# A change to a kernel

A Trainium2 kernel in raw Bass. Each change is traced through the code before it is run; then its result is given, and at the end why.

## The inputs

From the reference program:

~~~python
D_MODEL = 1024
BATCH = 1
SEQ = 256
DEPTH = 1
HG_HEADS = 4
HG_HEAD_K = 128
HG_HEAD_V = 128
HG_KEY = HG_HEADS * HG_HEAD_K
HG_VAL = HG_HEADS * HG_HEAD_V
GLA_HEADS = 4
GLA_HEAD_K = 64
GLA_HEAD_V = 128
GLA_KEY = GLA_HEADS * GLA_HEAD_K
GLA_VAL = GLA_HEADS * GLA_HEAD_V
GLA_GATE_RANK = 16
GLA_GATE_NORMALIZER = 16.0
MIX_WIDTH = HG_VAL + GLA_VAL
IN_SPLITS = (HG_KEY, HG_KEY, HG_VAL, HG_VAL, GLA_KEY, GLA_KEY, GLA_VAL, GLA_GATE_RANK, GLA_VAL)
IN_WIDTH = sum(IN_SPLITS)
CHUNK = 64
PEER_HEADS = 8
PEER_N_KEYS = 128
PEER_N_EXPERTS = PEER_N_KEYS * PEER_N_KEYS
PEER_QUERY_DIM = 256
PEER_HALF = PEER_QUERY_DIM // 2
PEER_TOPK = 16
PEER_BLOCK = 128
EPS = 1e-6
N_BRANCH = 4
BRANCH_W = D_MODEL // 2
DN_HEADS = 4
DN_DK = BRANCH_W // DN_HEADS
DN_DV = BRANCH_W // DN_HEADS
DN_CHUNK = 64
CONV_W = 4
GM_GROUPS = 4
GM_CH = BRANCH_W // GM_GROUPS
GM_CHUNK = 128
SW_HEADS = 8
SW_KV_HEADS = 2
SW_HD = BRANCH_W // SW_HEADS
SW_WINDOW = 128
SW_BLOCK = 128
MEM_LEN = 256
def setup_inputs(seed=0):
    out = dict(first_inputs(seed))
    for name, value in second_inputs(seed + 1).items():
        if name != "x":
            out[name + "_2"] = value
    return out
def setup_inputs(seed=0):
    import zlib
    import numpy as np
    out = dict(_drawn_inputs(seed))
    spreads = {}
    factors = {'hg_lower_logits': 4.292,
     'hg_norm_g': 3.03,
     'gla_norm_g': 2.877,
     'norm_mem_2': 6.334,
     'sinks_2': 120.897,
     'dn_norm_2': 4.532,
     'gm_norm_2': 8.0,
     'spatial_b_2': 5.462,
     'norm2_g': 2.878}
    for name, (base, spread) in spreads.items():
        noise = np.random.default_rng([zlib.crc32(name.encode()), seed]).standard_normal(out[name].shape)
        drawn = base * np.exp(spread * noise) if base else spread * noise
        out[name] = __import__('jax').numpy.asarray(drawn.astype(out[name].dtype))
    for name, factor in factors.items():
        out[name] = (out[name] * factor).astype(out[name].dtype)
    return out
~~~

## The kernel

This version passes the check below. Parts that the changes do not touch are left out, as marked.

~~~python
import concourse.bass as bass
from concourse import mybir
from contextlib import ExitStack
F32 = mybir.dt.float32
F32R = mybir.dt.float32r
U32 = mybir.dt.uint32
I32 = mybir.dt.int32
U8 = mybir.dt.uint8
ALU = mybir.AluOpType
ACT = mybir.ActivationFunctionType
AX = mybir.AxisListType
P = 128
D = 1024
T = 256
NT = T // P
# ... lines 16 to 22 left out
HEADS1 = 8
NF = 6
LEVELS = 7
# ... lines 26 to 34 left out
GRP = 2 * GT
GBUF = 2
# ... lines 37 to 73 left out
def bcast(ap, dim, n):
    a = ap.unsqueeze(dim)
    shape = list(a.shape)
    shape[dim] = n
    return a.broadcast_to(shape)
def head_rows(h):
    if h < 4:
        return h, slice(0, P)
    g = h - 4
    return 4 + g // 2, slice(64 * (g % 2), 64 * (g % 2) + 64)
PLACE = [0, 1, 4, 5, 2, 6, 3, 7]
def build(nc, t, out):
    ctx = ExitStack()
    with ctx:
        def sb(name, shape, dt=F32):
            return ctx.enter_context(nc.sbuf_tensor(name, shape, dt))
        def sem(name):
            return ctx.enter_context(nc.semaphore(name))
        def lease(*tensors):
            with ExitStack() as own:
                return [own.enter_context(nc.sbuf_tensor(name, shape, dt)) for name, shape, dt in tensors]
# ... lines 95 to 100 left out
        masks = sb("masks", [P, LEVELS + 1, P], U8)
# ... lines 102 to 113 left out
        ps = ctx.enter_context(nc.psum_tensor("ps", [P, 8, TILE], F32))
        C_N1, C_N2, C_PRE, C_MEM, C_LOG, C_BG, C_CONV, C_SB = 0, 8, 16, 24, 32, 40, 42, 90
        def arena(base, width):
            at = [0]
            def take(*shape, dt=F32):
# ... lines 119 to 121 left out
                assert at[0] + n <= width, (at[0], n)
                v = base[:, at[0]:at[0] + n]
                at[0] += n
# ... lines 125 to 141 left out
        sumsq_o = take_small(NT, HEADS1)
        mean_o = take_small(NT, HEADS1)
        rstd_o = take_small(NT, HEADS1)
# ... lines 145 to 154 left out
        qF = take1(NF, T)
        kF = take1(NF, T)
# ... lines 157 to 159 left out
        qd = take1(2, NF, T)
        kd = take1(2, NF, T)
# ... lines 162 to 168 left out
        own = scaled.rearrange("p n (h i) -> p n h i", h=HEADS1)
        cross = take1(HEADS1, P)
# ... lines 171 to 211 left out
        lvl_scores = sem("lvl_scores")
        lvl_kept = sem("lvl_kept")
# ... lines 214 to 259 left out
        tokens_of = ["hi", "gv", "hgate", "ggate", "wo0", "wo1", "dnz", "gmu", "gmv", "gmz", "swz", "xmz"]
        tokens_of += [f"gate{n}{h}" for n in range(NBR) for h in range(2)] + ["out0", "out1"]
        pieces = PIECES
        piece_no = {name: k for k, name in enumerate(pieces)}
        loaded_pieces = [name for name in pieces if name[:2] != "up"]
        load_no = {name: k for k, name in enumerate(loaded_pieces)}
        raw2, hi2, lo2 = (v[:].rearrange("p s a n -> p s (a n)") for v in (raw, hi, lo))
        def piece_slot(name):
            k = piece_no[name]
            return (k if k < NP1 else k - NP1) % 2
        def raw_slot(name):
            k = load_no[name]
            return (k if k < NP1 else k - NP1) % 2
        def piece_loads(name):
            k, s = load_no[name], raw_slot(name)
            return 16 * (k // 2 + 1 if k < NP1 else loads1[s] + (k - NP1) // 2 + 1)
        def raw_piece(name):
            if name[:2] == "up":
                return up_w[int(name[2])][:, :, int(name[3]) * TILE:(int(name[3]) + 1) * TILE]
            return raw2[:, raw_slot(name)]
        def part_of(v, name):
            v = v[:, piece_slot(name)]
            return v.rearrange("p (c n) -> p c n", c=4) if name[:2] == "up" else v
        up_order = [(k % 2, k // 2) for k in range(4)]
        def slot(name):
            return tile_no[name] % RING
        def tile_view(name):
            return ring[:, slot(name), :].rearrange("p (c n) -> p c n", c=KC)
        groups1 = ["hq0", "hq1", "hf0", "hf1", "gqk0", "gqk1", "glow", "hi0", "hi1", "gv0", "gv1",
                   "hgate0", "hgate1", "ggate0", "ggate1",
                   "mk0", "wq00", "wq01", "wq10", "wq11", "wq20", "wq21", "wq30", "wq31", "mk1", "mv0", "mv1"]
        group_no = {g: i for i, g in enumerate(groups1)}
        mem_bank = {"mk0": 2, "mk1": 3, "mv0": 2, "mv1": 3}
        def gbank(g):
            if g in mem_bank:
                return mem_bank[g]
            return int(g[3]) if g[:2] == "wq" else group_no[g] % 4
        def tile_used(name):
            return group_done, group_no[name + "1"] + 1
        takeP = arena(big[:], NKEY * T)
        scaled_p = takeP(NT, D)
        qT = takeP(HP, T)
        ssb = takeP(NT, HP, NKEY)
        srest = takeP(NT, 4, NKEY)
        stop_ = takeP(ROUNDS, 2, NT * 2, TOP)
        sidx = takeP(ROUNDS, 2, NT * 2, TOP, dt=U32)
        sidxf = takeP(ROUNDS, 2, NT * 2, TOP)
        cand = takeP(NT * 2, CAND)
        crest = takeP(NT * 2, CAND)
        best = takeP(NT, PH, TOP)
        pos = takeP(NT, PH, TOP, dt=U32)
        posi = takeP(3, NT, 2 * TOP, dt=U32)
        posf = takeP(3, NT, 2 * TOP)
        place = takeP(2, NT * 2, TOP)
        pick = takeP(2, 2, NT * 2, TOP, TOP)
        chosen = takeP(NT, 3, SLOTS)
        G = big[:].rearrange("p (t j) -> p t j", j=NKEY)
        takeR = arena(ring[:, 1, D:], KC * TILE - D)
        chosenT = takeR(3, T)
        hotA = takeR(GBUF, GRP, NKEY)
        takeR = arena(ring[:, 2, D:], KC * TILE - D)
        hotB = takeR(GBUF, GRP, NKEY)
        dist = takeR(GBUF, NKEY)
# ... lines 323 to 328 stand in the diff
        score_groups = [(r, n, slice(2 * h, 2 * h + 2)) for r in range(BY_HEAD) for h in range(2) for n in range(NT)]
        score_groups += [(r, n, slice(0, 4)) for r in range(BY_HEAD, ROUNDS) for n in range(NT)]
        def scores_until(r, h=1):
            return 4 * r + 2 * h + 2 if r < BY_HEAD else NT * (BY_HEAD + r + 1)
        U, V = 0, 1
        h_raw = raw[:, V].rearrange("p a n -> p (a n)").rearrange("p (b t) -> p b t", t=T)
        h_ahead = [h_first[:, 0], h_first[:, 1], h_keys[:, 0], h_keys[:, 1]] + [h_raw[:, b] for b in range(AHEAD - 4)]
        u_early = [ring[:, 2, 0:D], ring[:, 2, D:2 * D]]
        wh_odd, wl_odd = hi[:, U, 1, 0:T], hi[:, U, 1, T:2 * T]
        wh_third, wl_third = hi[:, U, 1, 2 * T:3 * T], hi[:, U, 1, 3 * T:4 * T]
        last_key = x2[:, 0, 0], x2[:, 1, 0]
        def key_out(j):
            homes = ((wh[:], wl[:]), (wh_odd, wl_odd), (wh_third, wl_third))
            return homes[1 + j % 2] if j < 4 else homes[(j + KEY_SHIFT) % 3 if j < AHEAD - 1 else 0]
        def half_after(k):
            return k - CHUNKS_BEFORE_BUILD
        take2 = arena(big[:], NKEY * T)
        u1 = take2(3108)
        u2 = take2(2048)
        u3 = take2(3072)
        u4 = take2(3072)
        u5 = take2(2048)
        u6 = take2(3072 + 512)
        zdn = take2(NT, TILE)
        gu = take2(NT, TILE)
        swz = take2(NT, TILE)
        xmqT = take2(4, T)
        gv2 = take2(NT, TILE)
        gz = take2(NT, TILE)
        swqT = take2(4, T)
        swkv = take2(TILE)
        prob = take2(3072)
        probT = take2(3072)
        xmz = take2(NT, TILE)
        rows = take2(656)
        window = take2(2, P)
        gm_gain, dn_gain = rows[:, 0:TILE], rows[:, TILE:TILE + P]
        a_log, dt_bias, sinks = rows[:, 640:644], rows[:, 644:648], rows[:, 648:656]
        scaled2 = u1[:, 0:2048].rearrange("p (n d) -> p n d", n=NT)
        convin = u1.rearrange("p (f t) -> p f t", f=3 * DH)
        a1 = arena(u1, 3108)
        LT, AQ, BT = a1(TH, P), a1(TH, P), a1(TH, P)
        norm_f = u2[:, 0:D]
        sqk = u2.rearrange("p (f t) -> p f t", f=2 * DH)
        a2 = arena(u2, 2048)
        X, Z = a2(TH, P), a2(TH, P)
        rep = u3.rearrange("p (a h m) -> p a h m", a=3, h=TH)
        a3 = arena(u3, 3072)
        Y, kbg, vb = a3(TH, P), a3(TH, P), a3(TH, P)
        convT = u4.rearrange("p (f t) -> p f t", f=3 * DH)
        a5 = arena(u5, 2048)
        du, wT, S1 = a5(TH, P), a5(DH, P), a5(DH, P)
        a6 = arena(u6, 3584)
        Dm, brow, qrow, qg = a6(TH, P), a6(TH, P), a6(TH, P), a6(DH, P)
        a3b = arena(brow.rearrange("p h c -> p (h c)"), 1024)
        kdl, vnew = a3b(DH, P), a3b(DH, P)
        ba_hi, ba_lo = (v[:, 0:KC * 2 * DH].rearrange("p (c n) -> p c n", c=KC) for v in (wh, wl))
        mkv = u4[:, 0:2048]
        mkT = mkv[:, 0:1024].rearrange("p (h m) -> p h m", h=XH)
        mv = mkv[:, 1024:2048].rearrange("p (n d) -> p n d", n=NT)
        baT = prob[0:2 * DH, 2048:2048 + T]
        wsT = probT[:, 0:4 * P].rearrange("p (g q) -> p g q", g=4)
        swkT, swv = swkv[:, 0:T], swkv[:, T:2 * T].rearrange("p (n d) -> p n d", n=NT)
# ... lines 392 to 531 left out
        def _(sp):
# ... lines 533 to 536 left out
            def load_piece(k):
# ... lines 538 to 540 left out
                elif k >= 2:
# ... lines 542 to 559 left out
            for k, (name, make) in enumerate(tiles1):
                if k == 0:
                    sp.wait_ge(piece_lo, NP1)
                elif k == 1:
                    sp.wait_ge(wout_done, 4)
                elif k >= RING:
# ... lines 566 to 611 left out
            sp.dma_start(rows, t["rows"].partition_broadcast(P)).then_inc(rows_loaded, 16)
# ... lines 613 to 637 left out
        def _(pool):
# ... lines 639 to 661 left out
            for l in range(LEVELS):
# ... lines 663 to 667 left out
                c = cum.rearrange("p f (b two m) -> p (f b) two m", two=2, m=m)
                d = dec[:, l % 2].rearrange("p f (b two m) -> p (f b) two m", two=2, m=m)
                mid = c[:, :, 0, m - 1:m].broadcast_to([P, NF * T // (2 * m), m])
# ... lines 671 to 675 left out
            pool.wait_ge(lvl_scaled, LEVELS - 1)
            last = cum[:, :, P - 1:P].broadcast_to([P, NF, P])
            pool.tensor_tensor(dec[:, 1, :, 0:P], last, cum[:, :, 0:P], ALU.subtract).then_inc(lvl_exponent, 1)
            for n in range(NT):
                pool.wait_ge(osum_done, n + 1)
                rsqrt(rstd_o[:, n], mean_o[:, n], sumsq_o[:, n], P, mhalf[:, 0:HEADS1]).then_inc(orstd_done, 1)
# ... lines 682 to 698 left out
            for g in range(NG):
                if g >= GBUF:
                    pool.wait_ge(g_mm, 2 * (g - GBUF) + 2)
                for k in range(GRP - POOL_ROWS, GRP):
                    at = slice(g * GRP + k, g * GRP + k + 1)
                    ins = pool.tensor_scalar(hotB[:, g % GBUF, k], iota, chosenT[:, 1, at], chosenT[:, 2, at], ALU.is_equal, ALU.mult)
# ... lines 705 to 707 left out
            for n in range(NT):
                one = slice(n, n + 1)
# ... lines 710 to 727 left out
        def _(act):
# ... lines 729 to 762 left out
            def piece_split_hi(name):
# ... lines 764 to 770 left out
                elif k >= 2:
# ... lines 772 to 792 left out
            for a in range(2):
                out_group(f"hq{a}", feat(qF[:, 2 * a:2 * a + 2]), ACT.Silu)
# ... lines 795 to 798 left out
            out_group("gqk0", feat(qF[:, 4:6]), ACT.Copy, scale=GLA_SCALE)
            split_2nd_after("gqk0")
            out_group("gqk1", feat(kF[:, 4:6]), ACT.Copy)
# ... lines 802 to 828 left out
            for l in range(1, LEVELS):
# ... lines 830 to 844 left out
            act.wait_ge(lvl_exponent, LEVELS + 1)
# ... lines 846 to 850 left out
            act.wait_ge(lvl_scores, 2 * (LEVELS + 1) + 1)
# ... lines 852 to 926 left out
            def hot_row(g):
                act.wait_ge(dist_done, g + 1)
                tok = slice(g * GRP, g * GRP + 1)
                act.activation(hotB[:, g % GBUF, 0], dist[:, g % GBUF], ACT.Relu, scale=minus_w[:, tok], bias=chosenT[:, 2, tok]).then_inc(onehot_by_act, 1)
# ... lines 931 to 1073 left out
            for l in range(1, LEVELS):
# ... lines 1075 to 1084 left out
                if l < LEVELS - 1:
# ... lines 1086 to 1093 left out
            def out_gates(n, h):
                for tau in range(NT):
                    if n >= 2:
                        act.wait_ge(up_out, 4 * (n - 2) + up_order.index((tau, h)) + 1)
                    out2(f"gate{n}{h}{tau}", gsb[:, n % 2, 2 * h + tau], ACT.Sigmoid)
# ... lines 1099 to 1172 left out
        def _(dve):
# ... lines 1174 to 1193 left out
                        ins = dve.tensor_scalar(dst[:, c], src, cols[:, gcol + c:gcol + c + 1], None, ALU.mult)
                    ins.then_inc(actT_done[1], 1)
            def copy_lo_T(rounded_before, gcol, chunks=range(KC)):
                for c in chunks:
                    dve.wait_ge(actT_done[0], rounded_before + 2 * (c // 2) + 2)
                    src = ps[:, 4 + c // 2, (c % 2) * T:(c % 2 + 1) * T]
                    dve.scalar_tensor_tensor(xl[:, c], src, cols[:, gcol + c:gcol + c + 1], xh[:, c].bitcast(F32), ALU.mult, ALU.subtract).then_inc(actT_done[1], 1)
            def copy_lo_tiles(rounded_before, *names):
                for n in range(NT):
                    for half in range(2):
                        dve.wait_ge(actT_done[0], rounded_before + 2 * n + half + 1)
                        cut = (slice(None), slice(4 * half, 4 * half + 4), slice(n * P, (n + 1) * P))
                        dve.tensor_tensor(xl[cut], ps[:, 4 + 2 * n + half, :].rearrange("p (c t) -> p c t", c=4), xh[cut].bitcast(F32), ALU.subtract).then_inc(actT_done[1], 1)
                    if n == 0:
                        piece_split_lo(*names)
            def piece_split_lo(*names):
                for name in names:
                    dve.wait_ge(piece_hi, piece_no[name] + 1)
                    dve.tensor_tensor(part_of(lo2, name), raw_piece(name), part_of(hi2, name).bitcast(F32), ALU.subtract).then_inc(piece_lo, 1)
            dve.wait_ge(hq0a_then_dnq0a_hi, 1)
            dve.tensor_tensor(lo2[:, 0, 0:D], raw2[:, 0, 0:D], hi2[:, 0, 0:D].bitcast(F32), ALU.subtract)
            copy_lo_T(0, C_N1, range(HALF))
            dve.wait_ge(piece_hi, 1)
            dve.tensor_tensor(lo2[:, 0, D:2 * D], raw2[:, 0, D:2 * D], hi2[:, 0, D:2 * D].bitcast(F32), ALU.subtract).then_inc(piece_lo, 1)
            copy_lo_T(0, C_N1, range(HALF, KC))
            piece_split_lo("hq1")
            logit = cols[:, C_LOG:C_LOG + 8].rearrange("p (a f) -> p a f", a=2)
            link(dve.tensor_tensor(lbm, logit[:, 0], logit[:, 1], ALU.max))
            dve.tensor_tensor(lbe, logit, bcast(lbm, 1, 2), ALU.subtract).then_inc(lb_in_then_sum, 1)
            dve.wait_ge(consts_made, 1)
            link(dve.tensor_tensor(xx, xi, xj, ALU.bitwise_xor))
            link(dve.tensor_copy(xf, xx))
            link(dve.tensor_tensor(xf, xf, upper[:], ALU.mult))
            for l in range(LEVELS + 1):
                mark(dve.tensor_scalar(ge[:, l], xf, float(1 << l), None, ALU.is_ge))
            wait_marked()
            dve.tensor_tensor(masks[:, 0:LEVELS], ge[:, 0:LEVELS], ge[:, 1:LEVELS + 1], ALU.subtract)
            dve.tensor_copy(masks[:, LEVELS], ident[:]).then_inc(masks_then_pool_rows_done, 1)
            piece_split_lo("hf0")
            dve.wait_ge(lb_exp_then_rest_out, 1)
            link(dve.tensor_tensor(lbs, lbe[:, 0], lbe[:, 1], ALU.add))
            link(dve.reciprocal(lbr, lbs))
            link(dve.tensor_tensor(lb, lbe[:, 0], lbr, ALU.mult))
            link(dve.tensor_scalar(lb1, lb, -1.0, 1.0, ALU.mult, ALU.add))
            mark(dve.memset(own, 0.0))
            piece_split_lo("hf1")
            mark(dve.memset(qd, 0.0))
            piece_split_lo("gqk0")
            mark(dve.memset(kd, 0.0))
            dve.wait_ge(group_out, group_no["hf1"] + 1)
            for f in range(4):
                mark(dve.tensor_scalar(gF[:, f], gF[:, f], lb1[:, f:f + 1], lb[:, f:f + 1], ALU.mult, ALU.add))
            wait_marked()
            dve.tensor_scalar(kF[:, 0:4], gF[:, 0:4], -1.0, 1.0, ALU.mult, ALU.add).then_inc(fgate_done, 1)
            piece_split_lo("gqk1", "glow", "hi0", "hi1")
            dve.wait_ge(softplus_done, 1)
            link(dve.tensor_scalar(zg, zg, 0.0, 1.0 / GATE_NORM, ALU.min, ALU.mult))
            link(dve.scalar_tensor_tensor(gF[:, 4:6], zabs, -1.0 / GATE_NORM, zg, ALU.mult, ALU.add))
            piece_split_lo("gv0")
            dve.wait_ge(logf_done, 1)
            for f in range(NF):
                for n in range(NT):
# ... lines 1256 to 1280 stand in the diff
                b = l % 2
                dve.wait_ge(lvl_decay, l + 1)
                if l >= 2:
                    dve.wait_ge(lvl_scores, 2 * l)
                half = lambda a: a.rearrange("p f (b two m) -> p (f b) two m", two=2, m=m)
                dve.tensor_tensor(half(qd[:, b])[:, :, 1, :], half(qF)[:, :, 1, :], half(dec[:, b])[:, :, 1, :], ALU.mult)
# ... lines 1287 to 1296 stand in the diff
            dve.wait_ge(group_out, group_no["ggate1"] + 1)
            for n in range(NT):
                for a in range(2):
                    g = gate1[:, n, a * TILE:(a + 1) * TILE].rearrange("p (h v) -> p h v", h=4)
                    mark(dve.tensor_tensor(g, g, bcast(gnorm[:, a], 1, 4), ALU.mult))
            for n in range(NT):
                dve.wait_ge(osq_done, n + 1)
                dve.tensor_reduce(sumsq_o[:, n], sqtmp[:, n].rearrange("p (h v) -> p h v", h=HEADS1), AX.X, ALU.add).then_inc(osum_done, 1)
                if n == 0:
                    piece_split_lo("wo01")
            wait_marked()
            for n in range(NT):
                dve.wait_ge(orstd_done, n + 1)
                for h in range(HEADS1):
                    dve.scalar_tensor_tensor(mixed[:, n, h * P:(h + 1) * P], ps[:, 4 + 2 * n + h // 4, (h % 4) * P:(h % 4 + 1) * P],
                                             rstd_o[:, n, h:h + 1], gate1[:, n, h * P:(h + 1) * P], ALU.mult, ALU.mult).then_inc(mixed_done, 1)
            copy_lo_tiles(8)
            piece_split_lo("wo10", "wo11")
            for k in range(4):
                half, n = k // 2, k % 2
                dve.wait_ge(wout_done, k + 1)
                part = resid[:, n, half * TILE:(half + 1) * TILE]
                dve.tensor_tensor(part, part, ps[:, 4 * half + n, :], ALU.add).then_inc(h_done, 1)
            for n in range(NT):
                dve.wait_ge(rstd_done, 4 + n)
                dve.tensor_scalar(scaled_p[:, n], resid[:, n], rstd_h[:, n:n + 1], None, ALU.mult).then_inc(scaled_done, 1)
            copy_out_T(8, actT, C_N2)
            iota16 = iota[:, 0:TOP]
            def round_picks(r, a):
                for n in range(NT):
                    dst = chosen[:, n, a].rearrange("p (h k) -> p h k", h=PH)[:, 2 * r:2 * r + 2]
                    mark(dve.tensor_reduce(dst, pick[:, r % 2, a, 2 * n:2 * n + 2], AX.X, ALU.add))
            for r in range(ROUNDS):
                halves = [(ssb[:, n, 4 * r + 2 * h + a], srest[:, n, 2 * h + a], stop_[:, r, a, 2 * n + h], sidx[:, r, a, 2 * n + h])
                          for n in range(NT) for h in range(2) for a in range(2)]
                pairs = [(n, 2 * r + h, 2 * n + h) for n in range(NT) for h in range(2)]
                def search(halves):
                    for score, rest, top, index in halves:
                        mark(dve.max(top[:, 0:8], score))
                    wait_marked()
                    for score, rest, top, index in halves:
                        mark(dve.max_index(index[:, 0:8], top[:, 0:8], score))
                        mark(dve.match_replace(rest, top[:, 0:8], score, NEG))
                    wait_marked()
                    for score, rest, top, index in halves:
                        mark(dve.max(top[:, 8:16], rest))
                    wait_marked()
                    for score, rest, top, index in halves:
                        mark(dve.max_index(index[:, 8:16], top[:, 8:16], rest))
                def search_pairs(heads):
                    step = slice(heads[0], None, 2 // len(heads))
                    of = [p for p in pairs if p[2] % 2 in heads]
                    for at, a0, a1, nb in ((0, 0, FULL, TOP), (FULL * TOP, FULL, TOP, 4)):
                        mark(dve.tensor_tensor(cand[:, step, at:at + (a1 - a0) * nb].rearrange("p c (a b) -> p c a b", b=nb),
                                               bcast(stop_[:, r, 0, step, a0:a1], 3, nb), bcast(stop_[:, r, 1, step, 0:nb], 2, a1 - a0), ALU.add))
                    wait_marked()
                    for n, h, k in of:
                        mark(dve.max(best[:, n, h, 0:8], cand[:, k]))
                    wait_marked()
                    for n, h, k in of:
                        mark(dve.max_index(pos[:, n, h, 0:8], best[:, n, h, 0:8], cand[:, k]))
                        mark(dve.match_replace(crest[:, k], best[:, n, h, 0:8], cand[:, k], NEG))
                    wait_marked()
# ... lines 1360 to 1375 left out
                if r == ROUNDS - 1:
                    top1 = einv
                    link(dve.tensor_copy(top1, best[:, :, :, 0]))
                    dve.tensor_tensor(best, best, bcast(top1, 3, TOP), ALU.subtract).then_inc(soft_in, 1)
# ... lines 1380 to 1389 left out
                for k, a in enumerate((1, 0)):
                    if r >= 2:
                        dve.wait_ge(pick_kept, 2 * (r - 2) + k + 1)
                    ins = dve.tensor_tensor(pick[:, r % 2, a], bcast(place[:, a], 3, TOP), bcast(bcast(iota16, 1, TOP), 1, 2 * NT), ALU.is_equal)
# ... lines 1394 to 1403 left out
            for n in range(NT):
                dve.tensor_tensor(chosen[:, n, 2].rearrange("p (h k) -> p h k", h=PH), best[:, n], bcast(einv[:, n], 2, TOP), ALU.mult).then_inc(picks_done, 1)
# ... lines 1406 to 1408 left out
            def onehots(g):
                buf, tok = g % GBUF, slice(g * GRP, (g + 1) * GRP)
                if g >= GBUF:
                    dve.wait_ge(g_mm, 2 * (g - GBUF) + 2)
                dve.tensor_tensor(hotA[:, buf], bcast(iota, 1, GRP), bcast(chosenT[:, 0, tok], 2, NKEY), ALU.is_equal)
                for k in range(1, GRP - POOL_ROWS):
                    at = slice(g * GRP + k, g * GRP + k + 1)
                    ins = dve.tensor_scalar(hotB[:, buf, k], iota, chosenT[:, 1, at], chosenT[:, 2, at], ALU.is_equal, ALU.mult)
# ... lines 1417 to 1423 left out
            def second_key(n, at, par, last=False):
# ... lines 1425 to 1431 left out
                dve.tensor_tensor(act_j, act_j, G[:, :, at].rearrange("p t j -> p (t j)"), ALU.mult).then_inc(prod_done, 1)
# ... lines 1433 to 1468 left out
            for n in (AHEAD, AHEAD + 1):
                second_key(n + 1, slice(n, n + 1), n % 2)
# ... lines 1471 to 1473 left out
            for n in range(NKEY - 2, NKEY):
                second_key(n + 1, slice(n, n + 1), n % 2, last=True)
# ... lines 1476 to 1489 left out
            for n in range(NT):
                one = slice(n, n + 1)
                dve.wait_ge(sumsq_done, 8 + n + 1)
                dve.scalar_tensor_tensor(mean_x[:, one], mean_f[:, one], EPS, meansq_x[:, one], ALU.mult, ALU.add).then_inc(hg_then_mean_done, 1)
            for n in range(NT):
                one = slice(n, n + 1)
# ... lines 1496 to 1509 left out
            for k, name in enumerate(("dnq", "dnk", "dnv")):
                dve.wait_ge(g2_out, g2_no[name + "1"] + 1)
                for tap in reversed(range(CONV)):
                    for f in range(4 * k, 4 * k + 4):
# ... lines 1514 to 1517 left out
                        elif tap:
# ... lines 1519 to 1529 left out
            dve.tensor_tensor(dz, ba[:, :, DH:2 * DH], bcast(dt_bias, 1, NT), ALU.add).then_inc(dz_done, 1)
            dve.wait_ge(dln_done, 1)
            link(dve.scalar_tensor_tensor(dsp, dz, 0.0, dsp, ALU.max, ALU.add))
            dve.scalar_tensor_tensor(dg, dsp, -1.0, bcast(nega, 1, NT), ALU.mult, ALU.mult).then_inc(dg_done, 1)
# ... lines 1534 to 1543 left out
            for a, v in enumerate((dg, brk, rqs)):
                ins = dve.tensor_copy(rep[:, a], bcast(v.rearrange("p n h -> p (n h)"), 2, P))
# ... lines 1546 to 1566 left out
            mark(dve.tensor_tensor(wsT, wsT, bcast(upper[:], 1, 4), ALU.mult))
# ... lines 1568 to 1570 left out
            def head_cols(k):
                return slice((k % DH) * P, (k % DH + 1) * P)
# ... lines 1573 to 1582 left out
            link(dve.tensor_tensor(BT, LT, bcast(masks[:, 0], 1, TH), ALU.mult))
            dve.tensor_tensor(Z, bcast(ident[:], 1, TH), BT, ALU.subtract).then_inc(z0_done, 1)
            def off_diagonal(l):
                dve.tensor_tensor(BT, LT, bcast(masks[:, l], 1, TH), ALU.mult).then_inc(bt_done, 1)
# ... lines 1587 to 1601 left out
            for l in range(1, LEVELS):
                if l < LEVELS - 1:
                    dve.wait_ge(y_mm, NT * l)
                    off_diagonal(l + 1)
                for n in range(NT):
                    part = slice(DH * n, DH * n + DH)
# ... lines 1608 to 1617 left out
            dve.tensor_tensor(AQ, AQ, bcast(upper[:], 1, TH), ALU.mult).then_inc(aq_done, 1)
# ... lines 1619 to 1629 left out
            for n in range(NT):
                zz = zdn[:, n].rearrange("p (h v) -> p h v", h=DH)
                mark(dve.tensor_tensor(zz, zz, bcast(dn_gain, 1, DH), ALU.mult))
# ... lines 1633 to 1648 left out
            for n in range(NT):
# ... lines 1650 to 1655 left out
                for b in range(SH // per):
                    mark(dve.scalar_tensor_tensor(pr[:, per * b:per * b + per], ps[:, banks[b], :].rearrange("p (h j) -> p h j", h=per), SHD ** -0.5,
                                                  bcast(add, 1, per), ALU.mult, ALU.add))
# ... lines 1659 to 1702 left out
            for n in range(NBR):
                if n:
                    piece_split_lo(f"up{n}0", f"up{n}1")
                for k, (tau, half) in enumerate(up_order):
# ... lines 1707 to 1711 left out
                    dve.wait_ge(g2_out, g2_no[f"gate{n}{half}{tau}"] + 1)
                    part_sum = merged[:, tau, half * TILE:(half + 1) * TILE]
                    g = gsb[:, n % 2, 2 * half + tau]
                    if n == 0:
                        dve.tensor_tensor(part_sum, g, ps[:, 4 + k, :], ALU.mult).then_inc(up_out, 1)
                    else:
                        link(dve.tensor_tensor(g, g, ps[:, 4 + k, :], ALU.mult))
                        dve.wait_ge(up_out, 4 * (n - 1) + up_order.index((tau, half)) + 1)
# ... lines 1720 to 1737 left out
        def _(pe):
# ... lines 1739 to 1794 left out
                return ps[:, gbank(g), :]
            def signal_of(name):
                return group_done if piece_no[name] < NP1 else g2_done
            def need_split(name, chunks=KC):
                if name != "hq0":
                    pe.wait_ge(piece_lo, piece_no[name] + 1)
                return tuple(v[:, piece_slot(name)].rearrange("p (c n) -> p c n", c=chunks) for v in (hi2, lo2))
            def three_products(o, cases, fresh=None, chunks=KC):
                for c in range(chunks):
                    if fresh is not None:
                        pe.wait_ge(actT_done[1], fresh + c + 1)
                    for k, (a, b) in enumerate(cases(c)):
                        ins = pe.matmul(o, a, b, start=(c == 0 and k == 0), stop=(c == chunks - 1 and k == 2))
                return ins
            def feature_tile(o, w, f, fresh=None):
                w_hi, w_lo = w
                cut = slice(f * P, (f + 1) * P)
                return three_products(o, lambda c: ((w_hi[:, c, cut], xh[:, c]), (w_hi[:, c, cut], xl[:, c]), (w_lo[:, c, cut], xh[:, c])), fresh)
            def token_tile(o, w, n, cut=slice(0, T)):
                w_hi, w_lo = w
                tok = slice(n * P, (n + 1) * P)
                return three_products(o, lambda c: ((xh[:, c, tok], w_hi[:, c, cut]), (xh[:, c, tok], w_lo[:, c, cut]), (xl[:, c, tok], w_hi[:, c, cut])))
            def feature_piece(name, tile_ready=lambda a: None):
                w = need_split(name)
                o = bank_for(name)
                for a in range(2):
                    tile_ready(a)
                    ins = feature_tile(o[:, a * T:(a + 1) * T], w, a, fresh=FRESH.get(name) if a == 0 else None)
                ins.then_inc(signal_of(name), 1)
            def feature_pieces(name):
                for s in range(2):
                    feature_piece(f"{name}{s}")
            def half_sum(o, name, n):
                w_hi, w_lo = need_split(name, HALF)
                s, tok = int(name[-1]), slice(n * P, (n + 1) * P)
                for c in range(HALF):
                    x_hi, x_lo = xh[:, HALF * s + c, tok], xl[:, HALF * s + c, tok]
                    for k, (a, b) in enumerate(((x_hi, w_hi), (x_hi, w_lo), (x_lo, w_hi))):
                        ins = pe.matmul(o, a, b[:, c], start=(s == 0 and c == 0 and k == 0), stop=(s == 1 and c == HALF - 1 and k == 2))
                return ins
            def token_piece(name, banks, signal, tile_ready=lambda n: None):
                s = int(name[-1])
                for n in range(NT):
                    tile_ready(n)
                    ins = half_sum(banks[n], name, n)
                    if s:
                        ins.then_inc(signal, 1)
                if s == 0:
                    ins.then_inc(half_mm, 1)
            def token_pieces(name):
                banks = [bank_for(f"{name}{n}") for n in range(NT)]
                for s in range(2):
                    token_piece(f"{name}{s}", banks, signal_of(f"{name}0"))
            pe.wait_ge(consts_made, 1)
            transpose_by_tile(scaled, lambda n: pe.wait_ge(scaled_done, n + 1), (20, 0, 15))
            for name in ("hq", "hf", "gqk"):
                feature_pieces(name)
            ins = feature_tile(bank_for("glow")[:, 0:T], need_split("glow"), 0)
            ins.then_inc(group_done, 1)
            pe.wait_ge(group_out, group_no["glow"] + 1)
            for a in range(2):
                if a == 0:
                    pe.wait_ge(params_loaded, 48)
# ... lines 1858 to 1871 stand in the diff
                    for n in range(NT):
                        ins = pe.transpose(ps[:, c // 2, (c % 2) * T + n * P:(c % 2) * T + (n + 1) * P], memtok[:, n, c * P:(c + 1) * P], ident[:])
                    if c % 2:
# ... lines 1875 to 1881 stand in the diff
                    name = LEVEL_PIECES1[l]
                    if name[-1] == "0":
                        banks = [bank_for(f"{name[:-1]}{n}") for n in range(NT)]
                    token_piece(name, banks, group_done)
                if l == LEVELS - 1:
                    pe.wait_ge(group_out, group_no["ggate1"] + 1)
# ... lines 1888 to 1897 stand in the diff
            ins.then_inc(lvl_scores, 1)
            for n in range(NT):
                if n:
                    pe.wait_ge(cross_out, 1)
                for h in range(HEADS1):
                    o = ps[:, 4 + 2 * n + h // 4, (h % 4) * P:(h % 4 + 1) * P]
                    ins = pe.matmul(o, own[:, n, PLACE[h]], vtok[:, n, h * P:(h + 1) * P], start=True, stop=(n == 0))
                    if n:
                        ins = pe.matmul(o, cross[:, PLACE[h]], vtok[:, 0, h * P:(h + 1) * P], start=False, stop=True)
                ins.then_inc(o_done, 1)
            def memory(first, last):
                for k in range(first, last):
                    if k == 0:
                        pe.wait_ge(memT_done, KC)
                    if k < 32 and k % 16 == 0:
                        pe.wait_ge(cols_then_mem_loaded, 64 + k)
                    g, step = (f"mk{k // 16}", k % 16) if k < 32 else (f"mv{(k - 32) // KC}", k % KC)
                    c = step % KC
                    if step == 0:
                        bank_free(g)
                        if g == "mv0":
                            need("mv")
                    if k < 32:
                        a, w = step // KC, (mk_half, mk_rest)[k // 16]
                        ins = pe.matmul(ps[:, gbank(g), a * T:(a + 1) * T], w[c][:, a * P:(a + 1) * P], memT[:, c], start=(c == 0), stop=(c == KC - 1))
                    else:
                        n = (k - 32) // KC
                        ins = pe.matmul(ps[:, gbank(g), :], memT[:, c, n * P:(n + 1) * P], tile_view("mv")[:, c], start=(c == 0), stop=(c == KC - 1))
                    if k in (15, 31, 39, 47):
                        ins.then_inc(group_done, 1)
            memory(0, 9)
            def mixed_ready(n):
                if n:
                    memory(9, 11)
                pe.wait_ge(mixed_done, (n + 1) * HEADS1)
            transpose_to_tiles(mixed, mixed_ready)
            pe.wait_ge(memT_done, KC)
            for half in range(2):
                for piece in range(2):
                    token_piece(f"wo{half}{piece}", [ps[:, 4 * half + n, :] for n in range(NT)], wout_done,
                                lambda n: pe.wait_ge(actT_done[1], 8 + 2 * n + 2))
            pe.wait_ge(actT_done[1], 16 - 4)
            memory(11, 14)
            pe.wait_ge(h_done, 4)
            for n in range(NT):
                pe.wait_ge(scaled_done, 2 + n + 1)
                for c in range(KC):
                    ins = pe.transpose(ps[:, 4 + c // 2, (c % 2) * T + n * P:(c % 2) * T + (n + 1) * P], scaled_p[:, n, c * P:(c + 1) * P], ident[:])
                    if n == NT - 1 and c % 2:
                        ins.then_inc(transposed, 1)
                if n == 0:
                    memory(14, 16)
            memory(16, 19)
            for k in range(2):
                pe.wait_ge(actT_done[k], 16)
            def key_scores(first, last, columns):
                pe.wait_ge(group_out, group_no[columns] + 1)
                for k in range(first, last):
                    r, n, part = score_groups[k]
                    if k >= 4:
                        pe.wait_ge(sub_out, k - 3)
                    for a in range(part.start, part.stop):
                        ins = pe.matmul(ps[:, 4 + k % 4, a * P:(a + 1) * P], qT[:, 4 * r + a, n * P:(n + 1) * P], keysT[:, 4 * r + a], start=True, stop=True)
# ... lines 1961 to 2024 left out
            def v_pass(n, par, first=False, last=False, key=(wh, wl)):
                pe.wait_ge(lo_done[V], n)
                pe.wait_ge(wl_done, n)
                for tau in range(NT):
                    tok = slice(tau * P, (tau + 1) * P)
                    for k, (w, v) in enumerate(((key[0], hi), (key[0], lo), (key[1], hi))):
                        for half in range(2):
                            ins = pe.matmul(ps[:, 4 + 2 * tau + half, :], w[:, tok], v[:, V, par, half * TILE:(half + 1) * TILE],
                                            start=(first and k == 0), stop=(last and k == 2))
                    if last and tau == 0:
# ... lines 2035 to 2069 left out
            for n in range(NT):
                for f in range(2 * DH):
                    at = n * 2 * DH + f
                    ins = pe.matmul(ps[:, 4, at:at + P], sqk[:, f, n * P:(n + 1) * P], ones, start=True, stop=True)
# ... lines 2074 to 2113 left out
            for n in range(NT):
                ins = token_tile(o[:, T + n * P:T + (n + 1) * P], w, n, slice(P, 2 * P))
# ... lines 2116 to 2125 left out
            for l in range(1, LEVELS):
# ... lines 2127 to 2139 left out
                if l == LEVELS - 1:
# ... lines 2141 to 2145 left out
                def transpose_new_z(tile):
                    if tile and l < LEVELS - 1:
# ... lines 2148 to 2157 left out
            pe.wait_ge(z_done, NT * (LEVELS - 1))
# ... lines 2159 to 2200 left out
            for n in range(NT):
                banks, per = SW_BANKS[n], SH // len(SW_BANKS[n])
                width = (n + 1) * P
                for h in range(SH):
                    half = slice(SHD * (h // 4), SHD * (h // 4) + SHD)
# ... lines 2206 to 2209 left out
            def sw_transpose(n):
# ... lines 2211 to 2214 left out
                for h in range(SH):
                    for b in range(n + 1):
                        at = (h * (n + 1) + b) * P
                        ins = pe.transpose(ps[:, (2 if n else 4) + at // TILE, at % TILE:at % TILE + P], pr[:, h, b * P:(b + 1) * P], ident[:])
# ... lines 2219 to 2243 left out
            def transpose_branch(n):
                y, b = (zdn, gu, swz, xmz)[n], 4 + 2 * (n % 2)
                pe.wait_ge(y_done[n], NT)
                for c in range(4):
                    for k in range(NT):
                        at = c * T + k * P
                        ins = pe.transpose(ps[:, b + at // TILE, at % TILE:at % TILE + P], y[:, k, c * P:(c + 1) * P], ident[:])
                ins.then_inc(yT_mm, 1)
            for n in range(NT):
                pr = prob[:, n * 1024:(n + 1) * 1024].rearrange("p (h j) -> p h j", h=XH)
                pe.wait_ge(xs_exp, n + 1)
                for h in range(XH):
                    for b in range(2):
                        at = (2 * h + b) * P
                        ins = pe.transpose(ps[:, 4 + 2 * n + at // TILE, at % TILE:at % TILE + P], pr[:, h, b * P:(b + 1) * P], ident[:])
# ... lines 2259 to 2276 left out
            for n in range(NBR):
# ... lines 2278 to 2280 left out
                for k, (tau, half) in enumerate(up_order):
# ... lines 2282 to 2288 left out
                    tok = slice(tau * P, (tau + 1) * P)
                    three_products(ps[:, 4 + k, :], lambda c: ((yh[:, 4 * n + c, tok], w_hi[:, c]), (yh[:, 4 * n + c, tok], w_lo[:, c]),
                                                               (yl[:, 4 * n + c, tok], w_hi[:, c])), chunks=4).then_inc(up_mm, 1)
            pe.wait_ge(g2_out, len(groups2))
            transpose_to_tiles(merged, lambda n: pe.wait_ge(merged_done, n + 3), (0, 5))
            for half in range(2):
                for s in range(2):
                    for n in range(NT):
# ... lines 2297 to 2301 left out
                        elif n:
                            ins.then_inc(half_mm, 1)
def layout(inputs):
# ... lines 2305 to 2331 left out
    def piece(name):
        w = whole.get(name)
        if w is None:
# ... lines 2335 to 2338 left out
            else:
                rows = w.shape[0] // 2
                w = w[int(name[-1]) * rows:(int(name[-1]) + 1) * rows]
# ... lines 2342 to 2345 left out
    r["rows"] = np.concatenate([a["gm_norm_2"][0], a["dn_norm_2"][0], a["a_log_2"][0], a["dt_bias_2"][0], a["sinks_2"][0]])
# ... lines 2347 to 2366 left out
~~~

## The check

Each version is built for the chip and then run in the instruction-level simulator with its race detector on. The run must end, and the outputs must be finite and agree with the reference within bounds. A version can fail by a data race, a semaphore race, a deadlock, NaN or inf, wrong values, a read of memory that it has not written, or a refusal by the build. The simulator fills memory that was never written with NaN and refuses most reads of bytes that still belong to an earlier tile.

## Change 1, to the kernel above

~~~diff
--- before.py
+++ after.py
@@ -323,6 +323,10 @@
         minus_w = takeR(T)
         h_first = takeR(2, T)
         xround = takeP(KC, T)
+        def later_half(a, m):
+            return a.rearrange("p (b two m) -> p b two m", two=2, m=m)[:, :, 1, :]
+        def kept_until(n, tau):
+            return 4 + NT * (n - 1) + tau + 1
         def round_keys(r, a):
             return bcast(sidxf[:, r, a], 2, TOP)
         keysT = mixed.rearrange("p n (a m) -> p (n a) m", m=NKEY)
@@ -1256,25 +1260,29 @@
                     tok = slice(n * P, n * P + P)
                     dve.tensor_tensor_scan(cum[:, f, tok], ones, gF[:, f, tok], 0.0, ALU.mult, ALU.add).then_inc(cum_done, 1)
             piece_split_lo("gv1")
-            def keep(n, mask):
+            def keep_diagonal():
                 for k in range(4):
                     tau, half = k // 2, k % 2
+                    dve.wait_ge(lvl_scores, tau + 1)
+                    dve.copy_predicated(own[:, tau, 4 * half:4 * half + 4, :], bcast(masks[:, LEVELS], 1, 4),
+                                        ps[:, 4 + k, :].rearrange("p (h i) -> p h i", h=4)).then_inc(lvl_kept, 1)
+            def keep_level(n):
+                m = 1 << (n - 1)
+                later = lambda a: later_half(a, m)
+                for tau in range(NT):
                     dve.wait_ge(lvl_scores, 2 * n + tau + 1)
-                    if n:
-                        dve.wait_ge(lvl_kept, 4 * (n - 1) + k + 1)
-                    dve.copy_predicated(own[:, tau, 4 * half:4 * half + 4, :], bcast(mask, 1, 4),
-                                        ps[:, 4 + k, :].rearrange("p (h i) -> p h i", h=4)).then_inc(lvl_kept, 1)
-            def keep_rectangles(n, m):
-                for k in range(4):
-                    tau, half = k // 2, k % 2
-                    dve.wait_ge(lvl_scores, 2 * n + tau + 1)
-                    dve.wait_ge(lvl_kept, 4 * (n - 1) + k + 1)
-                    for j in range(0, P, 2 * m):
-                        ins = dve.tensor_copy(own[j:j + m, tau, 4 * half:4 * half + 4, j + m:j + 2 * m],
-                                              ps[j:j + m, 4 + k, :].rearrange("p (h i) -> p h i", h=4)[:, :, j + m:j + 2 * m])
-                    ins.then_inc(lvl_kept, 1)
+                    dve.wait_ge(lvl_kept, 2 * tau + 2 if n == 1 else kept_until(n - 1, tau))
+                    at = own[:, tau].rearrange("p h (b two m) -> p h b two m", two=2, m=m)[:, :, :, 1, :]
+                    new = ps[:, 4 + 2 * tau:6 + 2 * tau, :].rearrange("p a (h c) -> p (a h) c", c=P)[:, :, 0:P // 2].rearrange("p h (b m) -> p h b m", m=m)
+                    mask = later(masks[:, n - 1])
+                    if m == 1:
+                        dve.copy_predicated(at[:, :, :, 0], bcast(mask[:, :, 0], 1, HEADS1), new[:, :, :, 0]).then_inc(lvl_kept, 1)
+                    elif m == P // 2:
+                        dve.copy_predicated(at[:, :, 0], bcast(mask[:, 0], 1, HEADS1), new[:, :, 0]).then_inc(lvl_kept, 1)
+                    else:
+                        dve.copy_predicated(at, mask.unsqueeze(1).broadcast_to([P, HEADS1, P // (2 * m), m]), new).then_inc(lvl_kept, 1)
             dve.wait_ge(masks_then_pool_rows_done, 1)
-            keep(0, masks[:, LEVELS])
+            keep_diagonal()
             piece_split_lo("hgate0")
             for l in range(LEVELS + 1):
                 m = 1 << l
@@ -1287,10 +1295,8 @@
                 dve.tensor_tensor(half(kd[:, b])[:, :, 0, :], half(kF)[:, :, 0, :], half(dec[:, b])[:, :, 0, :], ALU.mult).then_inc(lvl_scaled, 1)
                 if l == 0:
                     piece_split_lo("hgate1")
-                elif l < LEVELS - 1:
-                    keep(l, masks[:, l - 1])
                 else:
-                    keep_rectangles(l, m // 2)
+                    keep_level(l)
                 if 1 <= l <= 3:
                     piece_split_lo(next_piece(LEVEL_PIECES1[l - 1], 2))
             dve.wait_ge(params_loaded, 48)
@@ -1858,14 +1864,22 @@
                 ins = pe.matmul(ps[:, 7, a * T:(a + 1) * T], gate_up[:, a], glowT[0:RANK], start=True, stop=True)
             ins.then_inc(gate_mm, 1)
             token_pieces("hi")
-            def scores(n, q, k):
+            def diagonal_scores(q, k):
                 for tau in range(NT):
-                    if n:
-                        pe.wait_ge(lvl_kept, 4 * (n - 1) + 2 * tau + 2)
                     tok = slice(tau * P, tau * P + P)
                     for h in range(HEADS1):
                         f, rows = head_rows(h)
                         ins = pe.matmul(ps[:, 4 + 2 * tau + PLACE[h] // 4, (PLACE[h] % 4) * P:(PLACE[h] % 4 + 1) * P], k[rows, f, tok], q[rows, f, tok], start=True, stop=True)
+                    ins.then_inc(lvl_scores, 1)
+            def level_scores(n, q, k):
+                m = 1 << (n - 1)
+                for tau in range(NT):
+                    pe.wait_ge(lvl_kept, 2 * tau + 2 if n == 1 else kept_until(n - 1, tau))
+                    tok = slice(tau * P, tau * P + P)
+                    for h in range(HEADS1):
+                        f, rows = head_rows(h)
+                        at = (PLACE[h] % 4) * P
+                        ins = pe.matmul(ps[:, 4 + 2 * tau + PLACE[h] // 4, at:at + P // 2], k[rows, f, tok], later_half(q[rows, f, tok], m), start=True, stop=True)
                     ins.then_inc(lvl_scores, 1)
             def transpose_memory(chunks):
                 for c in chunks:
@@ -1875,7 +1889,7 @@
                         ins.then_inc(mem_T, 1)
             pe.wait_ge(softplus_done, 1)
             pe.wait_ge(fgate_done, 1)
-            scores(0, qF, kF)
+            diagonal_scores(qF, kF)
             token_pieces("gv")
             for l in range(LEVELS):
                 if l < 4:
@@ -1888,10 +1902,10 @@
                     pe.wait_ge(mem_scaled, NT)
                     transpose_memory(range(HALF))
                 pe.wait_ge(lvl_scaled, l + 1)
-                scores(l + 1, qd[:, l % 2], kd[:, l % 2])
+                level_scores(l + 1, qd[:, l % 2], kd[:, l % 2])
             pe.wait_ge(lvl_scaled, LEVELS + 1)
             transpose_memory(range(HALF, KC))
-            pe.wait_ge(lvl_kept, 4 * (LEVELS + 1))
+            pe.wait_ge(lvl_kept, kept_until(LEVELS, 1))
             for h in range(HEADS1):
                 f, rows = head_rows(h)
                 ins = pe.matmul(ps[:, 6 + PLACE[h] // 4, (PLACE[h] % 4) * P:(PLACE[h] % 4 + 1) * P], kd[rows, 1, f, 0:P], qd[rows, 1, f, P:T], start=True, stop=True)
~~~

### Trace

1. Hunks in order.
 - Hunk 1 adds helpers `later_half(a, m)` and `kept_until(n, tau)`. No storage is added.
 - Hunk 2 (DVE) replaces `keep` and `keep_rectangles` by `keep_diagonal` and `keep_level(n)`. It touches `own`, `masks`, PSUM banks 4-7, and waits on `lvl_scores` and `lvl_kept`. Increments per level go from 4 to 2.
 - Hunk 3 (DVE) calls `keep_level(l)` for l = 1..7.
 - Hunk 4 (PE) splits `scores` into `diagonal_scores` and `level_scores`. A level now writes 64 columns per head instead of 128.
 - Hunk 5 (PE) calls `diagonal_scores(qF, kF)`.
 - Hunk 6 (PE) calls `level_scores(l + 1, ...)`, and the last wait becomes `kept_until(LEVELS, 1)`.

2. Helpers. With NT = 2, `4 + NT * (n - 1) + tau + 1` gives 5, 6 for n=1, then 7, 8 for n=2, and 17, 18 for n=7. `keep_diagonal` increments four times: k=0,1 belong to tau 0 and k=2,3 to tau 1, so tau is complete at `2 * tau + 2`, which is 2 or 4. Each of the three branches of `keep_level` increments once per tau. The total is 4 + 7*2 = 18, equal to the final PE wait. The old total was 32, and the printed 4*(LEVELS+1) wait was changed with it. No other printed line waits on `lvl_kept`; left-out lines cannot be checked.

3. `lvl_scores` counts. The diagonal gives 1, 2. Level n gives 2n+1 and 2n+2, ending at 16 for n=7, then the cross product adds one for 17. ACT waits `2 * (LEVELS + 1) + 1` = 17. DVE's reuse wait `lvl_scores, 2 * l` for l=2 is 4, when level n=1 has read `qd[:, 0]`. These still match.

4. Can the loops deadlock? The PE order is the diagonal, then level 1 after `lvl_scaled` 1 and `lvl_kept` 2. DVE runs `keep_diagonal` before its l=0 scaling, so both arrive. At DVE l=1, scaling posts `lvl_scaled` 2 first, and then `keep_level(1)` waits `lvl_scores` 3, which PE's level 1 tau 0 posts without needing that keep. Level 2 on PE needs `lvl_scaled` 2 and `lvl_kept` 5. Middle, l=4: scaling waits `lvl_scores` 8, the end of level 3, which needed kept 7 and 8 from `keep_level(2)`, run at l=2. Last, l=7: scaling waits 14, the end of level 6, which needed kept 13, 14 from `keep_level(5)`. No cycle forms.

5. Bank ownership. `new = ps[:, 4 + 2 * tau:6 + 2 * tau, :]` reads banks 4,5 for tau 0 and 6,7 for tau 1 in one instruction. Could PE overwrite one of them early? `level_scores(n)` for that tau waits 2 or 4 at n=1, else `kept_until(n - 1, tau)`, posted by the sole reader of both banks. In the other direction, DVE waits `2 * n + tau + 1`, attached to the last matmul of that tau; the Trainium skill's TensorE page states that matmuls start and complete in program order, so one increment covers all eight heads. While DVE reads 4,5, PE may write 6,7: different banks. The cross product into 6,7 waits for 18, which also covers the later output into 4,5. Ordered.

6. Row tiles. Heads 4,6 use rows 0:64 and `PLACE` 2,3, the first bank; heads 5,7 use rows 64:128 and places 6,7, the second bank. The two half-row groups therefore write different banks, and the new narrower width leaves that placement intact.

7. Does `own` suffer an unordered write after write on DVE? Level 1 tau 0 waits 2, after both diagonal writes to tau 0; tau 1 waits 4. Level n waits `kept_until(n - 1, tau)`, the previous write to that tau. ScalarE, VectorE and GpSimdE queues are strict FIFO per the PSUM page, and only DVE increments this semaphore in printed lines, so a threshold names one write. The initial `memset(own, 0.0)` is marked and passed by `wait_marked()` before `kF`. `masks` is covered by `dve.wait_ge(masks_then_pool_rows_done, 1)`.

8. Index mapping. The score output has key on partitions and query along the free axis. With m = 1 << (n-1) = 1 << l, `qd` is scaled at half 1 with the same m. `later_half(q, m)` compacts queries with bit l set: compact column b*m+r is query 2*m*b+m+r. In `keep_level`, `at` uses the same split of `own`, and `new` splits 0:64 as (b m). First, m=1: column b goes to query 2b+1. Middle, m=8: b=0..7, r=0..7, column 9 goes to 25, and 16+8+1 = 25. Last, m=64: column r goes to 64+r. The merged `(a h)` index equals `PLACE[h]` because bank stride 512 is four heads of 128. Later reads use `own[:, n, PLACE[h]]`. Consistent.

9. Does dropping the other 64 queries lose anything? `masks[:, n - 1]` is `upper` times xor in [2^l, 2^(l+1)), so a set entry has i > j and therefore bit l set in i. All set entries are in the later half. For m=32 and 64 the old rectangle is the same key/query set. Keys outside the first half give stale but finite products from zeroed `kd`, and the mask rejects them.

10. Unwritten data? The level reads only columns 0:64 of each head block, all just written by eight matmuls of 64 columns. `start=True` clears bits, not data, and each matmul overwrites. The moving operand is precisely the half written at this level.

11. Operand shapes. m=1: `at[:, :, :, 0]`, mask and `new` are [128,8,64]. m=64: again [128,8,64]. m=2..32: [128,8,64/m,m], three free dimensions; the mask has step 0 over heads. The passing code uses three free dimensions in the `cand` add. DVE takes `new` from PSUM and mask from SBUF, one PSUM tensor input. Reading two banks in one instruction is supported by the advanced-details page. The matmul output is [128,64] against a moving [rows, 64/m, m]: 64 columns both ways, within a bank. Whether the builder compares dimensions or counts is not printed.

12. Weighing. Counts, banks, indices and ordering all close. The riskiest access is the two-bank strided `copy_predicated`, closed by `kept_until(n - 1, tau)` on PE and `2 * n + tau + 1` on DVE. The residue is builder acceptance of the new patterns, with no printed line against them. A pass is forecast.

Verdict before the run: it passes the check (chance of passing: 82 in 100).

### Result

The version passed the check. It also gave the right result on a Trainium2 chip.

## Why change 1 passed

A near version failed with a data race:

~~~text
PsumBankConflict: PSUM bank conflict (core 0): PE WRITE(ps) and the earlier PE WRITE(ps) both use PSUM bank 5, partitions 0-31, and nothing orders them: the earlier instruction is PE instruction #506 and engine PE is only synchronized with PE instructions through #453. PSUM collision: two Tensor Engine matmuls from different row tiles (stationary operands at SBUF partitions 0 and 64, tiling mode 64x128) write the same PSUM bank quadrant (partitions 0-127 and 0-127) without ordering. The PE array runs different row tiles of one tiling mode concurrently; on trn2 this is NRT error 1004 (PSUM_COLLISION) at 4 or more fp32 columns per matmul and silently wrong sums at 1-2 columns.
[cut]
~~~

From that version to this one:

~~~diff
--- before.py
+++ after.py
@@ -1274,5 +1274,5 @@
                     dve.wait_ge(lvl_kept, 2 * tau + 2 if n == 1 else kept_until(n - 1, tau))
                     at = own[:, tau].rearrange("p h (b two m) -> p h b two m", two=2, m=m)[:, :, :, 1, :]
-                    new = ps[:, 4 + 2 * tau + n % 2, :].rearrange("p (h b m) -> p h b m", h=HEADS1, m=m)
+                    new = ps[:, 4 + 2 * tau:6 + 2 * tau, :].rearrange("p a (h c) -> p (a h) c", c=P)[:, :, 0:P // 2].rearrange("p h (b m) -> p h b m", m=m)
                     mask = later(masks[:, n - 1])
                     if m == 1:
@@ -1875,13 +1875,10 @@
                 m = 1 << (n - 1)
                 for tau in range(NT):
-                    if n == 1:
-                        pe.wait_ge(lvl_kept, 2 * tau + 2)
-                    elif n > 2:
-                        pe.wait_ge(lvl_kept, kept_until(n - 2, tau))
+                    pe.wait_ge(lvl_kept, 2 * tau + 2 if n == 1 else kept_until(n - 1, tau))
                     tok = slice(tau * P, tau * P + P)
                     for h in range(HEADS1):
                         f, rows = head_rows(h)
-                        at = PLACE[h] * (P // 2)
-                        ins = pe.matmul(ps[:, 4 + 2 * tau + n % 2, at:at + P // 2], k[rows, f, tok], later_half(q[rows, f, tok], m), start=True, stop=True)
+                        at = (PLACE[h] % 4) * P
+                        ins = pe.matmul(ps[:, 4 + 2 * tau + PLACE[h] // 4, at:at + P // 2], k[rows, f, tok], later_half(q[rows, f, tok], m), start=True, stop=True)
                     ins.then_inc(lvl_scores, 1)
             def transpose_memory(chunks):
~~~

The easiest place to break is where a level packs eight heads into PSUM. By `head_rows`, heads 4 and 6 contract over `slice(0, 64)` and heads 5 and 7 over 64 to 127, so their stationary operands sit in different row tiles of the PE array. The PSUM page and the message give the same rule: different row tiles of one tiling mode must not write one bank and quadrant unordered. Queue order does not separate them.

The line that holds is `ps[:, 4 + 2 * tau + PLACE[h] // 4, at:at + P // 2]`. `PLACE` sends heads 4 and 6 to slots 2 and 3, the first bank, and heads 5 and 7 to slots 6 and 7, the second. Because every level reuses both banks, PE waits for `kept_until(n - 1, tau)`, and the reader spans `4 + 2 * tau:6 + 2 * tau`.

The near version wrote all heads of a level to bank `4 + 2 * tau + n % 2`. At n=1, tau 0 that is bank 5 for both row tiles. The message names bank 5, stationary operands at partitions 0 and 64, and tiling mode 64x128. The pair is likely two of heads 4 to 7; the message does not name heads. Disjoint columns did not help.

The trace in hindsight. The forecast was right. Step 6 decided it: it put the two half-row groups in "different banks", the property whose loss broke the near version, though it did not state the rule. Step 12 ranked the two-bank `copy_predicated` as riskier instead.

The recounts agree: `lvl_kept` ends at 4 + 14 = 18, `lvl_scores` reaches 16 before the cross product, l=4 waits for 8, l=7 waits for 14, and column 9 at m=8 maps to query 25.

Step 9 rested on the unprinted making of `upper`, though the removed rectangles show the same direction. Step 11 left builder acceptance of the new patterns open. The pass settles that, and the chip run gave the right result.

To carry over. When a change repacks narrower matmul outputs into PSUM banks, list each head's stationary start partition and tiling mode beside its bank: heads in different row tiles of one tiling mode that write the same quadrant need different banks, or a wait or an explicit drain between them, even where their columns are disjoint.
